# A change to a kernel

A Trainium2 kernel in raw Bass. Each change is traced through the code before it is run; then its result is given, and at the end why.

## The inputs

From the reference program:

~~~python
D_MODEL = 1024
BATCH = 1
SEQ = 256
DEPTH = 2
CHUNK = 64
Q_BLOCK = 128
HEAD_DIM = 64
ATTN_HEADS = D_MODEL // 128
CONV_GROUPS = D_MODEL // 256
HGRN_HEADS = D_MODEL // 256
CONV_WIDTH = 3
ATTN_W = ATTN_HEADS * HEAD_DIM
CONV_C = CONV_GROUPS * HEAD_DIM
HGRN_W = HGRN_HEADS * HEAD_DIM
D_MIX = ATTN_W + CONV_C + HGRN_W
IN_SIZES = (ATTN_W, ATTN_W, ATTN_W, ATTN_HEADS,
            CONV_C, CONV_C, CONV_C,
            HGRN_W, HGRN_W, HGRN_W, HGRN_W)
D_IN = sum(IN_SIZES)
IN_SPLITS = [int(v) for v in np.cumsum(IN_SIZES)[:-1]]
D_FF = (7 * D_MODEL) // 2
N_EXPERTS = 8
TOP_K = 2
N_DENSE = (DEPTH + 1) // 2
N_MOE = DEPTH // 2
EPS = 1e-6
FORGET_BIAS_MEAN = 3.0
MASK_VALUE = -1e30
MASK_LOG_DECAY = -1e4
TINY = 1e-30
GRID_W = 64
A_HEADS = 8
A_KV_HEADS = 2
A_GROUP = A_HEADS // A_KV_HEADS
A_HEAD_DIM = 64
AXIAL_THETA = 10000.0
B_HEADS = 8
B_QK_DIM = 32
B_V_DIM = 2 * B_QK_DIM
B_ROT_DIM = B_QK_DIM // 4
ROPE_THETA = 500000.0
C_HEADS = 8
C_Q_RANK = 384
def setup_inputs(seed=0):
    out = dict(first_inputs(seed))
    for name, value in second_inputs(seed + 1).items():
        if name != "x":
            out[name + "_2"] = value
    return out
def setup_inputs(seed=0):
    import zlib
    import numpy as np
    out = dict(_drawn_inputs(seed))
    spreads = {}
    factors = {'hgrn_lb_logits': 6.948,
     'moe_router_b': 4.407,
     'ln1_g_2': 6.103,
     'a_q_norm_2': 8.0,
     'a_k_norm_2': 8.0,
     'b_lambda_2': 5.302,
     'b_subln_2': 8.0,
     'c_q_norm_2': 8.0,
     'c_kv_norm_2': 8.0,
     'ln2_g_2': 3.248,
     'final_g_2': 2.739}
    for name, (base, spread) in spreads.items():
        noise = np.random.default_rng([zlib.crc32(name.encode()), seed]).standard_normal(out[name].shape)
        drawn = base * np.exp(spread * noise) if base else spread * noise
        out[name] = __import__('jax').numpy.asarray(drawn.astype(out[name].dtype))
    for name, factor in factors.items():
        out[name] = (out[name] * factor).astype(out[name].dtype)
    return out
~~~

## The kernel

This version passes the check below. Parts that the changes do not touch are left out, as marked.

~~~python
import itertools
from contextlib import ExitStack
import numpy as np
import concourse.bass as bass
from concourse import mybir
F32 = mybir.dt.float32
F32R = mybir.dt.float32r
ACT = mybir.ActivationFunctionType
ALU = mybir.AluOpType
AX = mybir.AxisListType.X
P = 128
S = 256
NT = S // P
D = 1024
DK = D // P
DEPTH = 2
HD = 64
NH = 8
SLOT = [0, 2, 1, 3]
UNIT = 2048
UC = UNIT // DK
# ... lines 22 to 29 left out
PB = 4
# ... lines 31 to 36 left out
NOPE, ROT = 64, 32
QW = NOPE + ROT
# ... lines 39 to 42 left out
GF = 512
# ... lines 44 to 65 left out
    def next(self, k=1):
        self.n += k
        return self.n
class Counts:
    def __init__(self):
        self.of = {}
    def next(self, sem, k=1):
        return self.of.setdefault(sem.name, Count()).next(k)
    def now(self, sem):
        return self.of.setdefault(sem.name, Count()).n
class Heads:
    def __init__(self, pair, value, place, dst, keys=S, bias=None, decay=None, less=None):
        self.pair, self.value, self.place, self.dst = pair, value, place, dst
        self.keys, self.bias, self.decay, self.less = keys, bias, decay, less
class Projection:
    def __init__(self, dst, tokens=False, scale=1.0, func=ACT.Copy, then=None, layer=None, wide=None):
        self.dst, self.tokens, self.scale, self.func = dst, tokens, scale, func
        self.then, self.layer, self.wide = then, layer, wide
def build(nc, io):
    ctx = ExitStack()
    with ctx:
        def sem(name):
            return ctx.enter_context(nc.semaphore(name))
# ... lines 89 to 92 left out
        hi_ready, lo_ready, unit_used = sem("hi_ready"), sem("lo_ready"), sem("unit_used")
# ... lines 94 to 108 left out
        scored, biased, max_ready, exped, probs_ready, turned, pt_ready, mixed, mixed_out = (
# ... lines 110 to 118 left out
        y_gated, y_hi, y_split = sem("y_gated"), sem("y_hi"), sem("y_split")
# ... lines 120 to 135 left out
        over_out_hi, over_out_lo, over_scattered, over_added = (
            sem(n) for n in ("over_out_hi", "over_out_lo", "over_scattered", "over_added"))
# ... lines 138 to 144 stand in the diff
            sem(n) for n in ("branch_gated", "merged_hi", "merged_ready", "merged"))
        top = (nc.sbuf_base + 63) // 64 * 64
# ... lines 147 to 153 left out
        class Region:
            def __init__(self, start):
                self.top = start
            def put(self, name, shape, dtype=F32):
                t = at(name, shape, self.top, dtype)
                self.top += rows(shape)
                return t
# ... lines 161 to 166 left out
        hT = base.put("hT", [P, DK, S])
        at_hhi = base.top
        hhi = base.put("hhi", [P, DK, S], F32R)
        at_hlo = base.top
        hlo = base.put("hlo", [P, DK, S], F32R)
# ... lines 172 to 190 left out
        PS = ctx.enter_context(nc.psum_tensor("PS", [P, 8, 512], F32))
        def banks(b, n):
            return PS[:, b:b + n, :].rearrange("p b c -> p (b c)")
        def pair(t, i):
            return t[:, 2 * i:2 * i + 2, :].rearrange("p t s -> p (t s)")
# ... lines 196 to 281 left out
        y2 = c2.put("y2", [P, 12, S])
        r = Region(c2.top)
        sg = c2.put("sg", [P, 24, S])
# ... lines 285 to 287 left out
        soft = c2.top
        tables["selCT"] = at("selCT_in", io["selCT"].shape, soft)
        rp = Region(soft)
        pb2 = [rp.put(f"pb2{i}", [P, 4, S]) for i in range(PB)]
        pt2 = [rp.put(f"pt2{i}", [P, 4, NT, P]) for i in range(2)]
# ... lines 293 to 301 stand in the diff
        at_qk = r.top
        qa = r.put("qa", [P, 6, S])
# ... lines 304 to 306 left out
        end2 = r.top
        r = Region(at_qk)
# ... lines 309 to 318 stand in the diff
        bhi = [r.put(f"bhi{i}", [P, 2, S], F32R) for i in range(3)]
        blo = [r.put(f"blo{i}", [P, 2, S], F32R) for i in range(3)]
# ... lines 321 to 340 left out
        def fox_heads(l):
            jobs = []
            for t in range(NT):
                for c in range(2):
                    def head(i, c=c):
                        return 4 * c + SLOT[i]
                    def operands(i, t=t, head=head):
                        h = head(i)
                        lo = HD * (h % 2)
                        return (qkT[lo:lo + HD, h // 2, t * P:(t + 1) * P],
                                qkT[lo:lo + HD, 4 + h // 2, 0:(t + 1) * P])
                    jobs.append(Heads(
# ... lines 353 to 357 left out
                        dst=yT[:, 2 * c:2 * c + 2, t * P:(t + 1) * P]))
            return jobs
        def axial_heads():
            jobs = []
            for t in range(NT):
                for c in range(2):
                    def operands(i, t=t, c=c):
                        h, lo = 4 * (i // 2) + 2 * c + i % 2, HD * (i // 2)
                        return qa[lo:lo + HD, h % 4, t * P:(t + 1) * P], qa[lo:lo + HD, 4, :]
                    jobs.append(Heads(operands,
                                      value=lambda i, b: va[:, b, i // 2 * HD:(i // 2 + 1) * HD],
                                      place=lambda i: (HD * (i % 2), i // 2),
                                      dst=y2[:, c:4:2, t * P:(t + 1) * P]))
            return jobs
        def four_heads(t, c, operands, value, y_tiles, less=None):
            return Heads(lambda i: operands(4 * c + SLOT[i], t),
                         value=value and (lambda i, b: value(4 * c + SLOT[i], b)),
                         place=lambda i: (HD * (SLOT[i] % 2), SLOT[i] // 2),
                         dst=y2[:, y_tiles + 2 * c:y_tiles + 2 * c + 2, t * P:(t + 1) * P], less=less)
        def diff_heads():
            jobs = []
            for t in range(NT):
                for c in range(2):
                    for part in range(2):
                        def operands(h, t, part=part):
                            lo = HD * (h % 2) + 32 * part
                            return qkb[lo:lo + 32, h // 2, t * P:(t + 1) * P], qkb[lo:lo + 32, 4 + h // 2, :]
                        jobs.append(four_heads(
                            t, c, operands, (lambda h, b: vb[:, b, h * HD:(h + 1) * HD]) if part else None, 4,
                            less=nlam[:, 2:3] if part else None))
            return jobs
# ... lines 389 to 395 stand in the diff
            out = [Projection(pair(qkb, i), scale=32 ** -0.5 if i < 2 else 1.0) for i in range(4)]
            out += [Projection(vb[:, :, i * UC:(i + 1) * UC], tokens=True, wide=NT) for i in range(2)]
            out += [Projection(pair(cc, i)) for i in range(3)]
            return out + [Projection(pair(sg, i), func=ACT.Tanh, scale=0.5) for i in range(12)]
        def sync_program(sp):
# ... lines 401 to 436 left out
            for j in range(DK // 2):
                sp.wait_ge(h_scaled, 4 * 5 + j + 1)
                sp.dma_start(io["out"][:, 2 * j:2 * j + 2, :], hT[:, 2 * j:2 * j + 2, :]).then_inc(stored, 16)
            sp.wait_ge(stored, 16 * (DK // 2))
        def scalar_program(act):
# ... lines 442 to 444 left out
            def after(sem, k=1):
                act.wait_ge(sem, C.next(sem, k))
            def step(ins):
                ins.then_inc(act_chain, 1)
                act.wait_ge(act_chain, C.next(act_chain))
# ... lines 450 to 454 left out
            def take():
                s = stream.next() - 1
                if s + LEAD < U_ALL:
                    split_hi(s + LEAD)
                return s + 1
# ... lines 460 to 468 left out
            def split_x(i, j):
                gain = norm_gain(i)
                x_pair(i, j)
                dst, done = (hhi, h_hi) if i % 2 else (uhi[i // 4], u_hi)
# ... lines 473 to 479 left out
            def root(bank, columns=False):
# ... lines 481 to 484 left out
                act.activation(rstd[:], PS[:, bank, 0:S], ACT.Sqrt, bias=epsc[:], scale=1.0 / D).then_inc(rooted, 1)
            def split_normed():
                for j in range(DK // 2):
                    after(h_scaled)
                    act.activation(hhi[:, 2 * j:2 * j + 2, :], hT[:, 2 * j:2 * j + 2, :], ACT.Copy).then_inc(h_hi, 1)
            def out_of(bank, dst, scale=1.0, func=ACT.Copy, wide=None):
                act.wait_ge(unit_used, take())
                src = PS[:, bank, :] if wide is None else PS[:, bank, :].rearrange("p (t c) -> p t c", t=wide)
                act.activation(dst, src, func, scale=scale).then_inc(drained, 1)
# ... lines 494 to 500 left out
            def take_out(filled):
                if filled:
                    f, used = filled
                    act.wait_ge(unit_used, used)
                    src = PS[:, 7, :] if f.wide is None else PS[:, 7, :].rearrange("p (t c) -> p t c", t=f.wide)
                    act.activation(f.dst, src, f.func, scale=f.scale).then_inc(drained, 1)
# ... lines 507 to 509 left out
            def head_root(bank, rows_, scale):
                after(hn_summed)
                act.activation(rs[0:rows_, :], PS[0:rows_, bank, 0:S], ACT.Sqrt, bias=epsc[0:rows_, :],
                               scale=scale).then_inc(hn_rooted, 1)
            def head_norm(src, nt, rows_, scale, sq):
                head_square(src, sq)
# ... lines 516 to 527 stand in the diff
                        m, z = stat[:, n % PB, 0:4], stat[:, n % PB, 4:8]
                        if n >= PB:
                            act.wait_ge(turned, turned_before + turns[n - PB + (jobs[n - PB].value is None)])
                        after(max_ready)
                        for i in range(4):
                            src = pb[:, i, 0:w] if j.bias else sp[:, i // 2, i % 2, 0:w]
                            ins = act.activation(pb[:, i, 0:w], src, ACT.Exp, bias=m[:, i:i + 1],
                                                 accum_out=z[:, i:i + 1])
                        ins.then_inc(exped, 1)
                    if n >= 2 and jobs[n - 2].value:
                        after(mixed)
                        act.activation(jobs[n - 2].dst, PS[:, 6, 0:2 * P].rearrange("p (t q) -> p t q", t=2),
                                       ACT.Copy).then_inc(mixed_out, 1)
                        C.next(mixed_out)
                    if 1 <= n <= len(jobs) and jobs[n - 1].value:
                        kb = jobs[n - 1].keys // P
                        tp = banks(4, 2).rearrange("p (h b q) -> p h b q", h=4, b=NT)
                        after(turned)
                        if k >= 2:
                            act.wait_ge(mixed, mixed_before + k - 1)
                        act.activation(pts[k % 2][:, :, 0:kb, :], tp[:, :, 0:kb, :], ACT.Copy).then_inc(pt_ready, 1)
                        k += 1
                    take_out(filled)
# ... lines 551 to 650 left out
            def experts():
                def up(n):
                    take()
                    used = take()
# ... lines 655 to 658 left out
                def down(n):
                    take()
                    used = take()
# ... lines 662 to 674 left out
            def over_round(r):
# ... lines 676 to 678 left out
                with act.Fori(0, NE) as e:
                    act.activation(xshi[:].rearrange("p k s -> p (k s)"),
                                   xghi[:, bass.ds(e, 1), :, :].rearrange("p a k s -> p (a k s)").bitcast(F32),
                                   ACT.Copy).then_inc(over_tokens, 1)
                    act.activation(pms[:], pm[:, bass.ds(e, 1), :].rearrange("p a s -> p (a s)").bitcast(F32),
                                   ACT.Copy).then_inc(over_tokens, 1)
                    for g in range(GE):
# ... lines 686 to 689 left out
                        act.activation(mahi[:].rearrange("p f s -> p (f s)"), PS[:, 6, :], ACT.Copy).then_inc(over_hi, 1)
                    act.wait_ge(over_used, e * (PER_G * GE) + ((r - 1) * U_MOE + PER_G * GE + 1))
                    act.activation(ohi[:], banks(0, 2), ACT.Copy).then_inc(over_out_hi, 1)
                    act.wait_ge(over_added, e * 4 + ((r - 1) * NE * 4 + 4))
            def second_mixer(l):
# ... lines 695 to 702 left out
                act.wait_ge(drained, C.now(drained))
# ... lines 704 to 710 left out
                act.activation(va[:].rearrange("p t c -> p (t c)"), PS[:, 4, 0:S], ACT.Copy).then_inc(va_ready, 1)
# ... lines 712 to 715 left out
                C.next(rope_done)
                attention(diff_heads(), pb2, pt2, fill_every=2)
# ... lines 718 to 723 stand in the diff
                head_norm(cc[:, 0:5, :], 5, 16, 1.0, hT[:, 0:5, :])
                after(hn_applied, 3)
                act.activation(chi[:], cc[:, 0:5, :], ACT.Copy).then_inc(latent_hi, 1)
                after(rope_done)
# ... lines 728 to 733 stand in the diff
                                   banks(2 * i, 2).rearrange("p (h s) -> p h s", s=S)[0:NOPE, :, :], ACT.Copy,
                                   scale=QW ** -0.5).then_inc(drained, 1)
                used = take()
                after(keys_done)
                act.activation(kc[0:NOPE, :, :], banks(4, 4).rearrange("p (h s) -> p h s", s=S)[0:NOPE, :, :],
                               ACT.Copy).then_inc(drained, 1)
                act.wait_ge(unit_used, used)
# ... lines 741 to 754 stand in the diff
                                       mg[:, 4 * jj + 2 * i:4 * jj + 2 * i + 2, :], ACT.Copy,
                                       scale=0.5).then_inc(merged_hi, 1)
                project_to_x(5 + 2 * l)
            def relu_ffn(l):
                def up(g):
# ... lines 760 to 764 left out
                    act.activation(bhi[i][:], rl[i][:].rearrange("p (t s) -> p t s", t=2), ACT.Copy).then_inc(ff_hi, 1)
# ... lines 766 to 794 left out
            act.activation(rows_hi_T[:].rearrange("p t d -> p (t d)"), banks(0, 4), ACT.Copy).then_inc(rows_hi, 1)
# ... lines 796 to 807 left out
        def vector_program(dve):
# ... lines 809 to 811 left out
            def after(sem, k=1):
                dve.wait_ge(sem, C.next(sem, k))
            def step(ins):
                ins.then_inc(dve_chain, 1)
                dve.wait_ge(dve_chain, C.next(dve_chain))
# ... lines 817 to 820 left out
            def take():
                s = stream.next() - 1
                if s + LEAD < U_ALL:
                    split_lo(s + LEAD)
                return s + 1
            def split_x(i, j):
                gain = norm_gain(i)
                hi, lo, taken, done = (hhi, hlo, h_hi, h_ready) if i % 2 else (uhi[i // 4], ulo[i // 4], u_hi, u_ready)
# ... lines 829 to 876 left out
            def head_inverse(rows_):
# ... lines 878 to 880 left out
                dve.tensor_tensor(rs_lo[0:rows_, :], rs[0:rows_, :], rs_hi[0:rows_, :].bitcast(F32),
                                  ALU.subtract).then_inc(hn_inverse, 1)
# ... lines 883 to 897 left out
            def rope(buf, nt, n, which, tmp):
# ... lines 899 to 907 left out
                dve.tensor_tensor(buf, buf, tmp, ALU.add).then_inc(rope_done, 1)
                C.next(rope_done)
            def rope_c(dst, src, turned_src, tmp, scale):
                wide = lambda x: x.unsqueeze(1).to_broadcast([ROT, src.shape[1], S])
                dve.scalar_tensor_tensor(out=tmp, in0=turned_src, scalar=scale, in1=wide(tables["sinC"][QW:P, :]),
                                         op0=ALU.mult, op1=ALU.mult)
                dve.scalar_tensor_tensor(out=dst, in0=src, scalar=scale, in1=wide(tables["cosC"][NOPE:QW, :]),
                                         op0=ALU.mult, op1=ALU.mult).then_inc(rope_taken, 1)
                C.next(rope_taken)
# ... lines 917 to 923 stand in the diff
                for n in range(len(jobs) + 2):
                    if n < len(jobs):
                        j, pb, b, w = jobs[n], pbs[n % PB], 2 * (n % 2), jobs[n].keys
                        sp = PS[:, b:b + 2, :].rearrange("p b (h k) -> p b h k", h=2)
                        m, z = stat[:, n % PB, 0:4], stat[:, n % PB, 4:8]
                        after(scored)
                        if j.bias:
                            if n >= PB:
                                dve.wait_ge(turned, turned_before + turns[n - PB])
                            for i in range(4):
                                col, mask = j.bias(i)
                                ins = dve.scalar_tensor_tensor(out=pb[:, i, 0:w], in0=sp[:, i // 2, i % 2, 0:w],
                                                               scalar=col, in1=mask, op0=ALU.add, op1=ALU.add)
                            ins.then_inc(biased, 1)
                            after(biased)
                            dve.tensor_reduce(m, pb[:, :, 0:w], AX, ALU.max, negate=True).then_inc(max_ready, 1)
                        else:
                            dve.tensor_reduce(m.rearrange("p (b h) -> p b h", b=2), sp[:, :, :, 0:w], AX, ALU.max,
# ... lines 942 to 947 stand in the diff
                        for i in range(4):
                            ins = dve.tensor_scalar(pb[:, i, 0:w], pb[:, i, 0:w], z[:, i:i + 1], None, ALU.mult)
                        if j.less is not None:
                            step(ins)
                            first = pbs[(n - 1) % PB]
                            ins = dve.scalar_tensor_tensor(out=first[:], in0=pb[:], scalar=j.less, in1=first[:],
                                                           op0=ALU.mult, op1=ALU.add)
                        ins.then_inc(probs_ready, 1)
# ... lines 956 to 961 stand in the diff
                dve.memset(cu[:, :, 0:2], 0.0)
                step(dve.tensor_tensor(cu[:, :, 2:2 + S], cc1[:], cx[:], ALU.mult))
# ... lines 964 to 968 left out
                dve.tensor_tensor(pair(yT, 2), flat(cb), flat(cy), ALU.mult).then_inc(conv_ready, 1)
            def levels(t, vs):
                for v in vs:
# ... lines 972 to 974 left out
                    dst = aT[:, t, :] if v == 0 else am
# ... lines 976 to 979 left out
                    if v:
                        dve.tensor_tensor(aT[:, t, :], aT[:, t, :], am[:], ALU.add).then_inc(level_added, 1)
# ... lines 982 to 990 left out
            def first_mixer(l):
# ... lines 992 to 994 left out
                used = take()
                dve.wait_ge(unit_used, used)
                scaled(7, flat(rq)).then_inc(rows_taken, 1)
                if l == 0:
# ... lines 999 to 1002 left out
                    dve.tensor_tensor(lb[:], lbw[:, 1, :], lbw[:, 0, :], ALU.subtract).then_inc(lb_shifted, 1)
# ... lines 1004 to 1180 left out
            def experts():
                def up(n):
                    for i in range(3):
                        take()
                    used = take()
# ... lines 1186 to 1197 left out
                def turn():
                    after(moe_hi)
                    dve.tensor_tensor(malo[:].rearrange("p f s -> p (f s)"), PS[:, 6, :],
                                      mahi[:].rearrange("p f s -> p (f s)").bitcast(F32),
                                      ALU.subtract).then_inc(moe_lo, 1)
# ... lines 1203 to 1217 left out
            def over_round(r):
# ... lines 1219 to 1222 left out
                with dve.Fori(0, NE) as e:
# ... lines 1224 to 1227 left out
                    for g in range(GE):
# ... lines 1229 to 1234 left out
                        dve.tensor_tensor(malo[:].rearrange("p f s -> p (f s)"), PS[:, 6, :],
                                          mahi[:].rearrange("p f s -> p (f s)").bitcast(F32),
                                          ALU.subtract).then_inc(over_lo, 1)
                    dve.wait_ge(over_out_hi, e + ((r - 1) * NE + 1))
                    dve.tensor_tensor(olo[:], banks(0, 2), ohi[:].bitcast(F32), ALU.subtract).then_inc(over_out_lo, 1)
                    for q in range(4):
# ... lines 1241 to 1246 stand in the diff
                dve.wait_ge(unit_used, used)
                scaled(4, pair(qa, 0)).then_inc(rows_taken, 1)
                normed(4 + 2 * l, True)
                used = take()
                dve.wait_ge(unit_used, used)
                scaled(5, pair(qa, 1)).then_inc(rows_taken, 1)
# ... lines 1253 to 1257 left out
                dve.tensor_reduce(nlam[:, 0:2], pr, AX, ALU.add).then_inc(lam_dotted, 1)
# ... lines 1259 to 1269 left out
                rope(qkb[:], 8, P, "B", hT[:])
                attention(diff_heads(), pb2, fill_every=2)
                g = nlam[:, 3:4]
# ... lines 1273 to 1314 stand in the diff
                        dve.scalar_tensor_tensor(out=mlo[:, ts, :], in0=mg[:, ts, :], scalar=0.5,
                                                 in1=mhi[:, ts, :].bitcast(F32), op0=ALU.mult,
                                                 op1=ALU.subtract).then_inc(merged_ready, 1)
                project_to_x(5 + 2 * l)
            def relu_ffn(l):
                def up(g):
                    i = g % 3
                    used = take()
                    if g == 0:
                        inverse()
                    dve.wait_ge(unit_used, used)
# ... lines 1326 to 1330 left out
                    dve.tensor_tensor(blo[i][:], rl[i][:].rearrange("p (t s) -> p t s", t=2),
                                      bhi[i][:].bitcast(F32), ALU.subtract).then_inc(ff_ready, 1)
# ... lines 1333 to 1366 left out
        def tensor_program(pe):
# ... lines 1368 to 1371 left out
            coming = {}
            def after(sem, k=1):
                pe.wait_ge(sem, C.next(sem, k))
            def empty(b, n, sem):
                emptied[b:b + n] = [(sem, C.next(sem))] * n
            def claim(b, n=1):
                for sem, value in dict.fromkeys(x for x in emptied[b:b + n] if x):
                    pe.wait_ge(sem, value)
                emptied[b:b + n] = [None] * n
            def mm(out, a, b, start, stop):
                return pe.matmul(out, a, b, start=start, stop=stop, skip_group_check=True)
            def mm3(out, a_hi, a_lo, b_hi, b_lo, start, stop):
                mm(out, a_hi, b_hi, start, False)
                mm(out, a_hi, b_lo, False, False)
                return mm(out, a_lo, b_hi, False, stop)
            def take():
                s = stream.next() - 1
                pe.wait_ge(lo_ready, s + 1)
                return whi[s % SPLIT], wlo[s % SPLIT]
            def arrive(k):
                if k in coming:
                    pe.wait_ge(*coming.pop(k))
# ... lines 1394 to 1396 left out
            def by_k(w, nk, cols):
                return w[:, 0:nk * cols].rearrange("p (k c) -> p k c", k=nk)
# ... lines 1399 to 1412 left out
            def unit_tok(bank, hi, lo, first=False):
                w_hi, w_lo = take()
                claim(bank)
                wh, wl = by_k(w_hi, DK, UC), by_k(w_lo, DK, UC)
# ... lines 1417 to 1481 left out
            def rope(buf, nt, n, which):
                out = banks(0, (nt + 1) // 2).rearrange("p (t s) -> p t s", s=S)
                for t in range(nt):
                    ins = mm(out[0:n, t, :], tables["rot" + which][0:n, 0:n], buf[:, t, :], True, True)
# ... lines 1486 to 1492 stand in the diff
                for n in range(len(jobs) + 2):
                    if n < len(jobs):
                        j, b, w = jobs[n], 2 * (n % 2), jobs[n].keys
# ... lines 1496 to 1510 left out
                    if n >= 2 and jobs[n - 2].value:
# ... lines 1512 to 1517 left out
                        for two in zip(low, high):
                            for b in range(j.keys // P):
                                for i in two:
                                    lo, col = j.place(i)
                                    ins = mm(PS[lo:lo + HD, 6, col * P:(col + 1) * P], j.value(i, b), pt[:, i, b, :],
                                             b == 0, b == j.keys // P - 1)
                        ins.then_inc(mixed, 1)
# ... lines 1525 to 1530 stand in the diff
                        tp = banks(4, 2).rearrange("p (h b q) -> p h b q", h=4, b=NT)
                        claim(4, 2)
# ... lines 1533 to 1539 left out
            def forget_logits(l):
                wf = vec1(l, "wf").rearrange("p (k h) -> p k h", k=DK)
                claim(5)
                pe.wait_ge(h_scaled, C.now(h_scaled))
# ... lines 1544 to 1578 left out
            def levels(t, vs):
                for v in vs:
# ... lines 1581 to 1584 left out
                    for h in range(4):
                        lo, g = HD * (h % 2), h // 2
# ... lines 1587 to 1592 left out
            def across():
                claim(0, 2)
                for h in range(4):
                    lo, g = HD * (h % 2), h // 2
# ... lines 1597 to 1600 left out
            def recurrence_out():
# ... lines 1602 to 1604 left out
                for h in range(4):
                    lo = HD * (h % 2)
# ... lines 1607 to 1813 left out
            def over_round(r):
                routed(r)
                with pe.Fori(0, NE) as e:
                    pe.wait_ge(over_tokens, e * 3 + ((r - 1) * NE * 3 + 3))
                    for g in range(GE):
                        n = (r - 1) * NG + g
                        for i in range(PER_G):
# ... lines 1821 to 1825 left out
                            for k in range(4):
                                if i < 4:
                                    kk, cs = 4 * (i % 2) + k, slice(k * GF, (k + 1) * GF)
                                    out, x_hi, x_lo = PS[:, 2 + i // 2, :], xshi[:, kk, :], xslo[:, kk, :]
                                    first, last = kk == 0, kk == DK - 1
                                else:
                                    ff, c = 2 * (i - 4) + k // 2, k % 2
                                    cs = slice(k // 2 * D + c * 512, k // 2 * D + (c + 1) * 512)
# ... lines 1834 to 1842 left out
            def second_mixer(l):
# ... lines 1844 to 1861 left out
                pe.wait_ge(va_ready, C.now(va_ready))
                attention(axial_heads(), pb2, pt2)
                fill(max(0, len(fillers) - 15))
                qkb_done = C.now(drained)
# ... lines 1866 to 1869 left out
                after(rope_done)
                attention(diff_heads(), pb2, pt2, fill_every=2)
                head_norm(4, lambda t: selw[:, t, :], lambda t: selT[:, t, :], 16, hT, [4, 5])
# ... lines 1873 to 1878 stand in the diff
                    w_hi, w_lo = take()
                    claim(2 * i, 2)
                    wh, wl = by_k(w_hi, 3, 4 * P), by_k(w_lo, 3, 4 * P)
                    out = banks(2 * i, 2).rearrange("p (h s) -> p h s", s=S)
                    for h in range(4):
                        for k in range(3):
                            cs = slice(h * P, (h + 1) * P)
                            ins = mm3(out[:, h, :], wh[:, k, cs], wl[:, k, cs], chi[:, k, :], clo[:, k, :],
                                      k == 0, k == 2)
                    ins.then_inc(unit_used, 1)
                    empty(2 * i, 1, drained)
                    empty(2 * i + 1, 1, rope_taken)
                w_hi, w_lo = take()
                wh, wl = by_k(w_hi, 2, UNIT // 2), by_k(w_lo, 2, UNIT // 2)
                claim(4, 4)
                out = banks(4, 4).rearrange("p (h s) -> p h s", s=S)
                for h in range(NH):
                    for k in range(2):
                        cs = slice(h * P, (h + 1) * P)
                        ins = mm3(out[:, h, :], wh[:, k, cs], wl[:, k, cs], chi[:, 3 + k, :], clo[:, 3 + k, :],
                                  k == 0, k == 1)
                ins.then_inc(keys_done, 1)
                claim(0, 2)
                for t in range(NT):
                    ts = slice(t * P, (t + 1) * P)
                    for k in range(2):
                        vh, vl = (w[:, k, :].rearrange("p (h c) -> p h c", h=NH)[:, :, NOPE:] for w in (wh, wl))
                        ins = mm3(PS[:, t, :], chi[:, 3 + k, ts], clo[:, 3 + k, ts], vh, vl, k == 0, k == 1)
                ins.then_inc(unit_used, 1)
# ... lines 1908 to 1934 stand in the diff
            first_mixer(0)
# ... lines 1936 to 1993 left out
    for which, (n, sp) in spans.items():
# ... lines 1995 to 2014 left out
def k_units(w, cols=UC):
    K, N = w.shape
    return w.reshape(K // P, P, N // cols, cols).transpose(2, 1, 0, 3).reshape(N // cols, P, -1)
# ... lines 2018 to 2024 left out
def pack(inp):
    f = np.float32
    units = []
# ... lines 2028 to 2037 left out
    for l in range(DEPTH):
# ... lines 2039 to 2046 left out
        lat[:, 640 + 96:640 + 112], lat[:, 640 + 112:] = w[:, 2960:2976], w[:, 2944:2960]
        units.append(k_units(lat))
# ... lines 2049 to 2059 stand in the diff
    wide = lambda w: w.reshape(NE, 2, 4, P, GE, GF).transpose(0, 4, 1, 3, 2, 5).reshape(NE, GE, 2, P, UNIT)
    dn = inp["moe_w_down"][0].reshape(NE, GE, 2, 2, P, D).transpose(0, 1, 2, 4, 3, 5).reshape(NE, GE, 2, P, UNIT)
    arrays["wm"] = np.concatenate([wide(inp["moe_w_gate"][0]), wide(inp["moe_w_up"][0]), dn], 2).reshape(U_MOE, P, UNIT)
# ... lines 2063 to 2098 left out
~~~

## The check

Each version is built for the chip and then run in the instruction-level simulator with its race detector on. The run must end, and the outputs must be finite and agree with the reference within bounds. A version can fail by a data race, a semaphore race, a deadlock, NaN or inf, wrong values, a read of memory that it has not written, or a refusal by the build. The simulator fills memory that was never written with NaN and refuses most reads of bytes that still belong to an earlier tile.

## Change 1, to the kernel above

~~~diff
--- before.py
+++ after.py
@@ -138,7 +138,7 @@
         lam_dotted, lam_exped = sem("lam_dotted"), sem("lam_exped")
         rope_turned, rope_taken, rope_done = (
             sem(n) for n in ("rope_turned", "rope_taken", "rope_done"))
-        keys_done = sem("keys_done")
+        keys_done, half_done = sem("keys_done"), sem("branch_half_done")
         va_turned, va_ready, kr_ready, latent_hi, latent_ready = (
             sem(n) for n in ("va_turned", "va_ready", "kr_ready", "latent_hi", "latent_ready"))
         gated, merged_hi, merged_ready, merged = (
@@ -293,9 +293,8 @@
         r = Region(soft)
         chi = r.put("chi", [P, 5, S], F32R)
         clo = r.put("clo", [P, 5, S], F32R)
-        r = Region(soft)
-        y2hi = r.put("y2hi", [P, 12, S], F32R)
-        y2lo = r.put("y2lo", [P, 12, S], F32R)
+        yahi = r.put("yahi", [P, 4, S], F32R)
+        yalo = r.put("yalo", [P, 4, S], F32R)
         r = Region(rp.top)
         cc = r.put("cc", [P, 6, S])
         vc = r.put("vc", [P, NT, 512])
@@ -309,10 +308,10 @@
         qc = r.put("qc", [P, NH, S])
         kc = r.put("kc", [P, NH, S])
         r = Region(rp.top)
-        mg = r.put("mg", [P, DK, S])
+        gs = [r.put(f"gs{i}", [P, 512]) for i in range(2)]
         mhi = r.put("mhi", [P, DK, S], F32R)
         mlo = r.put("mlo", [P, DK, S], F32R)
-        gs = [r.put(f"gs{i}", [P, 512]) for i in range(2)]
+        mg = hT
         end2 = max(end2, r.top)
         r = Region(soft)
         rl = [r.put(f"rl{i}", [P, 512]) for i in range(3)]
@@ -389,7 +388,8 @@
         def latent_heads():
             return [four_heads(t, c, lambda h, t: (qc[0:QW, h, t * P:(t + 1) * P], kc[0:QW, h, :]),
                                lambda h, b: vc[:, b, h * HD:(h + 1) * HD], 8)
-                    for t in range(NT) for c in range(2)]
+                    for c in range(2) for t in range(NT)]
+        latent_halves = [(1, jj, i) for jj in range(2) for i in range(2)]
         def waiting_projections1(l):
             return [Projection(flat(cc1), then="conv", layer=l), Projection(flat(rgs), func=ACT.Silu)]
         def waiting_projections2():
@@ -516,12 +516,16 @@
                 fill()
                 head_root(SUMS, rows_, scale)
                 fill()
-            def attention(jobs, pbs, pts, fill_every=1):
+            def attention(jobs, pbs, pts, fill_every=1, halves=(), early=None):
                 turned_before, mixed_before = C.now(turned), C.now(mixed)
                 turns = list(itertools.accumulate(j.value is not None for j in jobs))
                 k = 0
                 for n in range(len(jobs) + 2):
                     filled = split_ahead() if n % fill_every == 0 else None
+                    if n < len(halves) and halves[n][2] == 0:
+                        take()
+                    if early and n > len(jobs):
+                        early()
                     if n < len(jobs):
                         j, pb, b, w = jobs[n], pbs[n % PB], 2 * (n % 2), jobs[n].keys
                         sp = PS[:, b:b + 2, :].rearrange("p b (h k) -> p b h k", h=2)
@@ -718,6 +722,7 @@
                 act.wait_ge(mixed_out, C.now(mixed_out))
                 head_norm(y2[:, 4:8, :], 4, 16, 1.0 / HD, hT[:, 0:4, :])
                 C.next(hn_applied, 2)
+                act.activation(yahi[:], y2[:, 0:4, :], ACT.Copy).then_inc(y_hi, 1)
                 fill(max(0, len(fillers) - 12))
                 act.wait_ge(drained, C.now(drained))
                 act.wait_ge(hn_applied, C.now(hn_applied))
@@ -728,6 +733,8 @@
                 act.activation(kc[NOPE:QW, :, :], cc[NOPE:QW, 5:6, :].to_broadcast([ROT, NH, S]),
                                ACT.Copy).then_inc(kr_ready, 1)
                 fill(len(fillers))
+                take()
+                act.activation(hhi[:, 0:4, :], y2[:, 4:8, :], ACT.Copy).then_inc(y_hi, 1)
                 for i in range(2):
                     act.wait_ge(unit_used, take())
                     act.activation(qc[0:NOPE, 4 * i:4 * i + 4, :],
@@ -741,14 +748,15 @@
                 act.activation(vc[:].rearrange("p t c -> p (t c)"), banks(0, 2), ACT.Copy).then_inc(drained, 1)
                 C.next(drained, 4)
                 C.next(rope_done, 2)
-                attention(latent_heads(), pb2, pt2)
-                act.wait_ge(mixed_out, C.now(mixed_out))
-                act.wait_ge(mixed, C.now(mixed))
-                for n in range(3):
-                    act.activation(y2hi[:, 4 * n:4 * n + 4, :], y2[:, 4 * n:4 * n + 4, :], ACT.Copy).then_inc(y_hi, 1)
+                take()
+                def latent_hi_of(c):
+                    act.wait_ge(mixed_out, C.now(mixed_out))
+                    act.activation(hhi[:, 4 + 2 * c:6 + 2 * c, :], y2[:, 8 + 2 * c:10 + 2 * c, :],
+                                   ACT.Copy).then_inc(y_hi, 1)
+                attention(latent_heads(), pb2, pt2, halves=latent_halves, early=lambda: latent_hi_of(0))
+                latent_hi_of(1)
                 for jj in range(2):
-                    for n in range(3):
-                        take()
+                    take()
                     for i in range(2):
                         after(merged)
                         act.activation(mhi[:, 4 * jj + 2 * i:4 * jj + 2 * i + 2, :],
@@ -917,7 +925,19 @@
                 dve.wait_ge(rope_taken, C.now(rope_taken))
                 dve.tensor_tensor(dst, dst, tmp, ALU.add).then_inc(rope_done, 1)
                 C.next(rope_done)
-            def attention(jobs, pbs, fill_every=1):
+            def gate(n, jj, i, bank):
+                dst = pair(mg, 2 * jj + i)
+                dve.scalar_tensor_tensor(out=gs[i][:] if n else dst, in0=pair(sg, 4 * n + 2 * jj + i), scalar=1.0,
+                                         in1=PS[:, bank, :], op0=ALU.add, op1=ALU.mult).then_inc(gated, 1)
+                after(gated)
+                if n:
+                    ins = dve.tensor_tensor(dst, dst, gs[i][:], ALU.add)
+                if n == 1:
+                    step(ins)
+                if n == 2:
+                    ins.then_inc(merged, 1)
+                    C.next(merged)
+            def attention(jobs, pbs, fill_every=1, halves=(), early=None):
                 turned_before = C.now(turned)
                 turns = list(itertools.accumulate(j.value is not None for j in jobs))
                 C.next(turned, turns[-1])
@@ -942,6 +962,10 @@
                                               negate=True).then_inc(max_ready, 1)
                     if n % fill_every == 0:
                         fill()
+                    if n < len(halves) and halves[n][2] == 0:
+                        used = take()
+                    if early and n > len(jobs):
+                        early()
                     if n < len(jobs):
                         after(exped)
                         step(dve.reciprocal(z, z))
@@ -956,6 +980,12 @@
                         C.next(probs_ready)
                         if j.value is None:
                             dve.wait_ge(probs_ready, C.now(probs_ready))
+                    if n < len(halves):
+                        if halves[n][2]:
+                            dve.wait_ge(unit_used, used)
+                        else:
+                            after(half_done)
+                        gate(*halves[n], 7)
             def short_conv(l):
                 w = vec1(l, "conv").rearrange("p (t j) -> p t j", t=2)
                 dve.wait_ge(drained, C.now(drained))
@@ -1241,6 +1271,9 @@
                         dve.wait_ge(over_scattered, e * 4 + ((r - 1) * NE * 4 + q + 1))
                         dve.tensor_tensor(pair(xT, q), pair(xT, q), PS[:, 2 + q, :], ALU.add).then_inc(over_added, 1)
                     dve.wait_ge(over_added, e * 4 + ((r - 1) * NE * 4 + 4))
+            def split_y(lo, y, hi):
+                after(y_hi)
+                dve.tensor_tensor(lo, y, hi.bitcast(F32), ALU.subtract).then_inc(y_split, 1)
             def second_mixer(l):
                 used = take()
                 inverse()
@@ -1273,42 +1306,38 @@
                 step(dve.tensor_scalar(g, vec2(l, "lam_init"), -1.0, 1.0, ALU.mult, ALU.add))
                 step(dve.tensor_tensor(g, g, vec2(l, "bsub"), ALU.mult))
                 head_norm(y2[:, 4:8, :], 4, 16, lambda t: g, [4, 5])
+                split_y(yalo[:], y2[:, 0:4, :], yahi[:])
                 fill(max(0, len(fillers) - 12))
                 gains = lambda t: vec2(l, "cq")[:, t:t + 1] if t < 3 else vec2(l, "ckv")[:, t - 3:t - 2]
                 head_norm(cc, 5, 16, gains, [4, 5])
                 after(latent_hi)
                 dve.tensor_tensor(clo[:], cc[:, 0:5, :], chi[:].bitcast(F32), ALU.subtract).then_inc(latent_ready, 1)
-                rope_c(cc[NOPE:QW, 5:6, :], cc[NOPE:QW, 5:6, :], cc[QW:P, 5:6, :], hT[NOPE:QW, 0:1, :], 1.0)
+                rope_c(cc[NOPE:QW, 5:6, :], cc[NOPE:QW, 5:6, :], cc[QW:P, 5:6, :], y2[NOPE:QW, 8:9, :], 1.0)
                 fill(len(fillers))
+                used = take()
+                dve.wait_ge(unit_used, used)
+                for i in range(2):
+                    gate(0, 0, i, 6 + i)
                 for i in range(2):
                     dve.wait_ge(unit_used, take())
                     hs, out = slice(4 * i, 4 * i + 4), banks(2 * i, 2).rearrange("p (h s) -> p h s", s=S)
-                    rope_c(qc[NOPE:QW, hs, :], out[NOPE:QW, :, :], out[QW:P, :, :], hT[NOPE:QW, hs, :], QW ** -0.5)
+                    rope_c(qc[NOPE:QW, hs, :], out[NOPE:QW, :, :], out[QW:P, :, :], y2[NOPE:QW, 8:12, :], QW ** -0.5)
                 take()
                 C.next(drained, 4)
-                attention(latent_heads(), pb2)
-                for n in range(3):
-                    after(y_hi)
-                    dve.tensor_tensor(y2lo[:, 4 * n:4 * n + 4, :], y2[:, 4 * n:4 * n + 4, :],
-                                      y2hi[:, 4 * n:4 * n + 4, :].bitcast(F32), ALU.subtract).then_inc(y_split, 1)
+                split_y(hlo[:, 0:4, :], y2[:, 4:8, :], hhi[:, 0:4, :])
+                used = take()
+                dve.wait_ge(unit_used, used)
+                for i in range(2):
+                    gate(0, 1, i, 2 + i)
+                latent_lo_of = lambda c: split_y(hlo[:, 4 + 2 * c:6 + 2 * c, :], y2[:, 8 + 2 * c:10 + 2 * c, :],
+                                                 hhi[:, 4 + 2 * c:6 + 2 * c, :])
+                attention(latent_heads(), pb2, halves=latent_halves, early=lambda: latent_lo_of(0))
+                latent_lo_of(1)
                 for jj in range(2):
-                    for n in range(3):
-                        used = take()
-                        dve.wait_ge(unit_used, used)
-                        b = 4 + 2 * ((3 * jj + n) % 2)
-                        for i in range(2):
-                            dst = pair(mg, 2 * jj + i)
-                            dve.scalar_tensor_tensor(out=dst if n == 0 else gs[i][:], in0=pair(sg, 4 * n + 2 * jj + i),
-                                                     scalar=1.0, in1=PS[:, b + i, :], op0=ALU.add,
-                                                     op1=ALU.mult).then_inc(gated, 1)
-                            after(gated)
-                            if n:
-                                ins = dve.tensor_tensor(dst, dst, gs[i][:], ALU.add)
-                            if n == 1:
-                                step(ins)
-                            if n == 2:
-                                ins.then_inc(merged, 1)
-                                C.next(merged)
+                    used = take()
+                    dve.wait_ge(unit_used, used)
+                    for i in range(2):
+                        gate(2, jj, i, 4 + 2 * jj + i)
                     for i in range(2):
                         after(merged_hi)
                         ts = slice(4 * jj + 2 * i, 4 * jj + 2 * i + 2)
@@ -1486,7 +1515,26 @@
                 ins.then_inc(rope_turned, 1)
                 empty(0, (nt + 1) // 2, rope_taken)
                 fill()
-            def attention(jobs, pbs, pts, fill_every=1):
+            def branch_half(w_hi, w_lo, i, hi, lo, bank, rounds=(range(4),)):
+                wh, wl = by_k(w_hi, 4, 512), by_k(w_lo, 4, 512)
+                for ks in rounds:
+                    for f in range(2):
+                        for k in ks:
+                            arrive(("y", k))
+                            cs = slice((2 * i + f) * P, (2 * i + f + 1) * P)
+                            ins = mm3(PS[:, bank, f * S:(f + 1) * S], wh[:, k, cs], wl[:, k, cs], hi[:, k, :],
+                                      lo[:, k, :], k == 0 and f == 0, k == 3)
+                return ins
+            def branch_unit(bank, hi, lo, rounds=(range(4),)):
+                w_hi, w_lo = take()
+                claim(bank, 2)
+                for ks in rounds:
+                    for i in range(2):
+                        ins = branch_half(w_hi, w_lo, i, hi, lo, bank + i, (ks,))
+                ins.then_inc(unit_used, 1)
+                empty(bank, 1, gated)
+                empty(bank + 1, 1, gated)
+            def attention(jobs, pbs, pts, fill_every=1, halves=()):
                 before = C.now(probs_ready)
                 C.next(probs_ready, len(jobs))
                 turns = weighs = 0
@@ -1525,6 +1573,13 @@
                         empty(6, 1, mixed_out)
                     if n % fill_every == 0:
                         fill()
+                    if n < len(halves):
+                        i = halves[n][2]
+                        if i == 0:
+                            held = take()
+                        claim(7)
+                        branch_half(*held, i, hhi[:, 0:4, :], hlo[:, 0:4, :], 7).then_inc(unit_used if i else half_done, 1)
+                        empty(7, 1, gated)
                     if 1 <= n <= len(jobs) and jobs[n - 1].value:
                         j = jobs[n - 1]
                         buf = pbs[(n - 1 - (j.less is not None)) % PB]
@@ -1873,6 +1928,8 @@
                 fill(max(0, len(fillers) - 12))
                 head_norm(5, lambda t: tables["selC"][:, t, :], lambda t: selCT[:, t, :], 16, hT, [4, 5])
                 fill(len(fillers))
+                coming["y", 0] = (y_split, C.next(y_split))
+                branch_unit(6, yahi, yalo)
                 C.next(rope_taken)
                 after(latent_ready)
                 for i in range(2):
@@ -1908,27 +1965,16 @@
                 empty(4, 4, drained)
                 keys_out = C.now(drained)
                 empty(0, 2, drained)
+                branch_unit(2, yahi, yalo)
                 after(rope_done, 3)
                 after(kr_ready)
                 pe.wait_ge(drained, keys_out)
-                attention(latent_heads(), pb2, pt2)
-                for n in range(3):
-                    coming["y", n] = (y_split, C.next(y_split))
+                coming["y", 0] = (y_split, C.next(y_split))
+                attention(latent_heads(), pb2, pt2, halves=latent_halves)
+                for c in range(2):
+                    coming["y", 2 * c] = (y_split, C.next(y_split))
                 for jj in range(2):
-                    for n in range(3):
-                        b = 4 + 2 * ((3 * jj + n) % 2)
-                        w_hi, w_lo = take()
-                        claim(b, 2)
-                        arrive(("y", n))
-                        wh, wl = by_k(w_hi, 4, 512), by_k(w_lo, 4, 512)
-                        for f in range(4):
-                            for k in range(4):
-                                cs = slice(f * P, (f + 1) * P)
-                                ins = mm3(PS[:, b + f // 2, f % 2 * S:(f % 2 + 1) * S], wh[:, k, cs], wl[:, k, cs],
-                                          y2hi[:, 4 * n + k, :], y2lo[:, 4 * n + k, :], k == 0, k == 3)
-                        ins.then_inc(unit_used, 1)
-                        empty(b, 1, gated)
-                        empty(b + 1, 1, gated)
+                    branch_unit(4 + 2 * jj, hhi[:, 4:8, :], hlo[:, 4:8, :], (range(2), range(2, 4)))
                 split_in_pairs(merged_ready)
                 project_to_x(mhi, mlo)
             after(consts_set, 2)
@@ -2049,11 +2095,11 @@
         units.append(k_units(w[:, 2976:]))
         both = [h * QW + d for h in range(NH) for d in [*range(QW), *range(QW - ROT // 2, QW), *range(NOPE, QW - ROT // 2)]]
         uq = k_units(inp["c_w_uq_2"][l][:, both], 512)
+        branch = [k_units(inp["w_branch_2"][l][n], 512) for n in range(3)]
+        units.append(branch[0][0:1])
         units.append(np.concatenate([uq, np.zeros((2, P, UNIT - uq.shape[2]), f)], 2))
         units.append(k_units(inp["c_w_ukv_2"][l], 1024))
-        for jj in range(2):
-            for n in range(3):
-                units.append(k_units(inp["w_branch_2"][l][n][:, jj * 512:(jj + 1) * 512], 512))
+        units += [branch[0][1:2], branch[1], branch[2]]
         units.append(k_units(inp["w_out_2"][l]))
         units += pipelined(k_units(inp["w_ff1_2"][l])[:, None], down_units(inp["w_ff2_2"][l]))
     arrays = {"ws": np.concatenate(units, 0)}
~~~

### Trace

1. Hunks in diff order.
   - Semaphore `half_done` added.
   - `y2hi`/`y2lo` dropped. `yahi`/`yalo` [P,4,S] follow `chi`/`clo` at `soft`.
   - `gs` moves to `rp.top`, before `mhi`, `mlo`. `mg = hT`.
   - `latent_heads` runs c outer, t inner. `latent_halves` has four entries.
   - ACT: `attention` gains `halves`/`early`; `yahi` and `hhi` are filled from `y2`; takes are moved.
   - DVE: `gate`, `split_y`; `rope_c` scratch becomes `y2` tiles 8:12; gates move earlier.
   - PE: `branch_half`, `branch_unit`; halves run on bank 7; whole units on banks 6-7, 2-3, 4-5, 6-7.
   - `pack`: the branch units are reordered.

2. Weight order. `pack` now gives branch0/jj0, uq (2 units), ukv, branch0/jj1, branch1 (2), branch2 (2): nine.
   - PE takes 1 (`branch_unit(6)`), 2, 1, 1 (`branch_unit(2)`), 2 (`held = take()` at n=0 and 2), 2: nine.
   - ACT takes 1, 2, 1, 1, 2 in attention, 2: nine. DVE takes 1, 2, 1, 1, 2, 2: nine.
   - `k_units(w,512)` on [512,1024] gives [2,P,2048], indexed by jj and read as `by_k(w,4,512)`. The content matches the old column slices.
   - `unit_used` gets one increment per unit. A half pair raises `half_done` for i=0 and `unit_used` for i=1, so the count stays aligned.

3. Do the accumulation flags survive? Start is now `k == 0 and f == 0`.
   - f=0,k=0 clears the bank's written bits, and f=1 writes columns 256:512. Its first matmul, without start, meets clear bits and overwrites. The Trainium skill's PSUM page names this idiom: first flag once per bank, disjoint columns.
   - Rounds (0,1),(2,3): bank b gets f0 k0,k1, then f1 k0,k1, then bank b+1, then k2,k3 in both. Start fires once per bank, and later rounds find the bits set and add. The sums are right.

4. SBUF bytes at `soft`: chi 0-5120, clo 5120-10240, yahi 10240-14336, yalo 14336-18432. pb2[2] is 8192-12288, pb2[3] 12288-16384, pt2[0] 16384-20480.
   - Is `yahi` written over live diff probabilities? ACT first runs `act.wait_ge(mixed_out, C.now(mixed_out))`. Each `mixed_out` follows `after(mixed)`, so PE has finished with pb2 and pt2. `yalo` follows `y_hi`.
   - Does latent attention overwrite `yahi` while `branch_unit(2, yahi, yalo)` reads it? ACT's exp into pb2[2] at n=2 needs `max_ready`, hence `scored`, which PE issues after that unit. Matmuls complete in program order. `pt2[0]` waits for `turned`, which PE also issues after that unit. Ordered.

5. `gs` at rp.top+0..4096 covers cc tiles 0-3. vc is 6144-10240, qc starts at 10240, kc at 18432.
   - First `gs` write is gate n=1 at attention n=0. The last readers of cc[0:5] are the `chi` copy (`after(latent_hi)`) and the `clo` subtract (the gates' later `gated` waits), both before it. Tile 5 at 5120 is untouched.
   - `mhi` (4096-12288) and `mlo` (to 20480) cover vc, qc and part of kc. They are written only after `merged`, which needs the `unit_used` of `branch_unit(4,...)`, after all attention matmuls.
   - The region shrinks by 8192 bytes. The `soft` region stays under `rp.top` (18432 against 24576).

6. `mg = hT`: is anything in hT still live at `gate(0, 0, i, 6 + i)`? The cc `head_norm` squares sit in hT[0:5] and PE sums them. DVE's normalisation depends on the root of that sum and precedes the gate. The `rope_c` scratch, formerly hT, now lies in y2 8:12, so gated tiles are not overwritten. The result survives until the `mhi`/`mlo` copies.

7. Scratch y2[64:96, 8:12]: both qc calls share it, where hT slices were distinct.
   - Call 0's add reads it, then call 1's first instruction writes it. This is a write after a read on one in-order engine. The Vector engine page says the next op does not start until the pipe empties, and its warning concerns reads after writes. Within each call `dve.wait_ge(rope_taken, ...)` stands before the add.
   - Against ACT's latent output: it needs `mixed`, and PE passed `after(rope_done, 3)`. Ordered. Both copies start at partition 64, as hT's did.

8. hhi/hlo reuse. ACT writes hhi[0:4] after all the fills, whose outputs wait on `unit_used`, so the projection matmuls have read hhi. The source y2[4:8] is covered by `act.wait_ge(hn_applied, C.now(hn_applied))`. DVE writes hlo after that `y_hi`. The buffers aliased through `at_hhi` are in left-out lines.

9. Is sg complete before the first gate? PE's `claim(6,2)` waits for bank 7's last `drained`, then `unit_used` releases DVE. ACT increments in order, so all sg tiles written through bank 7 are finished.

10. `y_hi`/`y_split` counts, relative: ACT raises 1 (yahi), 2 (hhi 0:4), 3 and 4 (latent). DVE splits in the same order. PE assigns `("y",0)`=1, then 2 before attention, then 0→3 and 2→4. Each is popped by `arrive` before the key is reused: `branch_unit(6)`, half n=0, then k=0 and k=2 of `branch_unit(4, ...)`.

11. `gated`: DVE order is banks 6,7,2,3, then four on bank 7, then 4,5,6,7. PE `empty` values 1..12 follow the same order. `claim(4,4)` for the keys waits for 1 and 2; a claim of banks 2-3 would wait for 3 and 4. The score claim itself is in left-out lines.
    - `branch_unit(2)` claims qc's `drained` and `rope_taken` on banks 2 and 3.

12. Can the halves deadlock?
    - n=0: PE scores 0, computes the half on bank 7, raises `half_done`. DVE reduces, takes, waits for `exped`, scales, waits for `half_done`, gates. ACT's exp needs only `max_ready`.
    - n=1: PE scores 1, `claim(7)` waits for DVE's n=0 gate, raises `unit_used`, then turns job 0. DVE n=1 waits on `unit_used` after scaling. ACT waits on `turned` after its exp 1, so DVE is not blocked.
    - n=2: ACT's take may need an older unit used; half n=1 is already past. PE mixes job 0 after ACT's copy from n=1. Half n=2 needs gate n=1, which needs only PE n=1.
    - n=3 repeats. n=4 has no half. n=5 runs `early`. No cycle.

13. `early` at n=5: does y2[8:10] exist? With c outer, jobs 0 and 1 fill tiles 8:10. ACT has issued outputs for jobs 0,1,2 and `latent_hi_of` waits for them. `latent_hi_of(1)` waits for job 3 as well. DVE's `latent_lo_of(0)` waits for `y_hi`. hhi[4:6] feeds k=0,1 and hhi[6:8] feeds k=2,3, matching the arrive keys.

14. Gate hazards: the n=0 write to `dst` is waited by `after(gated)`. The n=1 add is waited by `step`. The n=2 add raises `merged`, and DVE reads mg for `mlo` only after `merged_hi`. `gs[0]` reuse for jj=1 lies behind `merged_hi`. `in1` is the only PSUM input and sg is in SBUF: legal.

15. Weighing. Counts, banks, flags and live ranges all close on printed lines. The riskiest new access is `yahi`/`yalo` lying over pb2 and pt2, closed by `mixed_out` before and by `scored`/`max_ready` after. Next is the shared y2 scratch, closed by DVE order and `after(rope_done, 3)`. Left-out aliases of hhi and the claim before the scores are the residue. The forecast is that the version passes.

Verdict before the run: it passes the check (chance of passing: 85 in 100).

### Result

The version failed with a data race.

~~~text
RaceCondition: Single-core race (core 0)
WRITE(y2_159) without proper synchronization with prior op READ(y2_159) which is DVE instruction #1186, but this WRITE is only synchronized with DVE instructions through #1185.
Prior Instruction I-7227 : DVE TensorTensor wait:S[rope_taken]>=4 out=[dt.float32@qc_180_set+131072:[[2048, 32], [1, 1024]]] in=[dt.float32@qc_180_set+131072:[[2048, 32], [1, 1024]], dt.float32@y2_159_set+198656:[[3072, 32], [1, 1024]]] op=AluOpType.add  update:S[rope_done]++1
Current Instruction I-7231 : DVE TensorScalarPtr wait:S[unit_used]>=439 out=[dt.float32@y2_159_set+198656:[[3072, 32], [1, 1024]]] in=[dt.float32@PS_set+394240:[[4096, 32], [1, 1024]], 0.10206207261596575, dt.float32@sinC_155_set+24576:[[256, 32], [0, 4], [1, 256]]] op0=AluOpType.mult reverse0=False op1=AluOpType.mult reverse1=False apply_transpose=False is_tensor_scalar_addr=False is_scalar_tensor_tensor=True is_tensor_tensor_scan=False negate_second_output=False 
~~~

## Trying a fix

The message pairs two Vector instructions on `y2_159`, partitions 64 to 95, 1024 columns. I-7227, DVE instruction #1186, is the final add of the first qc `rope_c`, reading `tmp`. I-7231 is the first product of the second call, writing it; its wait, `unit_used` at 439, leaves it synchronized with DVE only through #1185. The changed qc call passes `y2[NOPE:QW, 8:12, :]` in both rounds, where `hT[NOPE:QW, hs, :]` gave disjoint tiles. Step 7 saw this reuse but took engine order as sufficient. Within a call, `rope_taken` covers the products, not the add. The repair can supply a wait for the add. `rope_c` already raises `rope_done` there, so waiting at its end covers all three calls; distinct scratch would need four more tiles. The first call, on `cc`, is already covered by the gates' `gated` waits.

~~~diff
--- before.py
+++ after.py
@@ -925,5 +925,5 @@
                 dve.wait_ge(rope_taken, C.now(rope_taken))
                 dve.tensor_tensor(dst, dst, tmp, ALU.add).then_inc(rope_done, 1)
-                C.next(rope_done)
+                dve.wait_ge(rope_done, C.next(rope_done))
             def gate(n, jj, i, bank):
                 dst = pair(mg, 2 * jj + i)
~~~

Each `rope_c` now ends only after its add has read the scratch, so the next product may overwrite it. The wait uses the value that the same add raises, so it needs no other engine and leaves every count and address unchanged. The `gs` reuse is closed by `step` and `merged_hi`. What remains is a second fault hidden behind this one, likely in the aliases or claims that rest on left-out lines. Chance of passing: 82 in 100.

The patched version passed the check.

The pass confirms that the wait closes the reported pair, and the check found no second fault behind it, contrary to "What remains is a second fault"; it was not run on a chip. The patch closes the pair by a real completion wait. Only the one between the two `qc` calls is needed by the check. Those after the `cc` call and the last `qc` call are additional.

## Why change 1 failed

The deciding rule comes from the race message: a Vector write needs a wait or an explicit drain that covers an earlier read of the same bytes, even when that read is the Vector engine's own. Before the change, disjoint `hT` slices kept the pair apart.

On trn2 the Trainium skill's Vector engine page protects the failing order by its held model, which has no vendor document behind it: the PSUM input of the second `qc` call's first product starts at partition 96, while the last PSUM read, `out[NOPE:QW, :, :]`, started at 64, so the instruction waits for all earlier Vector work. By that model only the checker objects; not run on a chip.

The trace in hindsight. Step 7 found the exact pair, asked about it, and closed it wrongly: "This is a write after a read on one in-order engine." It took the pipeline flush as ordering, noting that the page's warning concerns reads after writes. That page adds that a next op that is not held starts earlier, and the held test was never applied. Nor does a chip argument answer a race detector.

The printed code showed the gap: `rope_c` waits on `rope_taken` before its add and on nothing after it.

Step 15 repeated the error with "closed by DVE order". Its `after(rope_done, 3)` is a tensor-engine wait and orders nothing between the two Vector trips.

To carry over. When a change folds per-trip scratch slices into one shared slice, look for a completion wait or an explicit drain between the last read in one trip and the first write in the next, pairs on the Vector engine included, and do not let the Vector engine's order stand in for it under this race detector.
